# Adaptive-norm convolution and attention layers with dense and mixture-of-experts feed-forward

A Trainium2 kernel in Tile, and a series of changes to it. Each change is traced through the code, then its result is given.

The kernel runs 256 tokens of width 1024 through a layer with a depthwise convolution and a dense feed-forward, then a layer with attention and eight experts, with scale, shift and gate vectors made by `Ada` from the conditioning vector. Weights arrive mostly by DMAs from the sync queue into the `raw` slots; ScalarE and VectorE split most of them into high and low `F32R` halves, and `mm3` adds three TensorE products per block in PSUM. The eight PSUM banks are shared out as three of tag `mm`, four of `acc` and one of `side`. The convolution's taps are divided among VectorE, GpSimd with ScalarE, and TensorE. The scheduler derives every semaphore from the reads and writes of each tile, gives a tile its slot at its first write, and releases the slot after the tile's last accessor.

## The inputs

The reference program's inputs, by name, type and shape:

~~~text
x: float32 [1, 256, 1024]
c: float32 [1, 1024]
ada_w: float32 [2, 1024, 6144]
ada_b: float32 [2, 6144]
ln_g: float32 [2, 2, 1024]
ln_b: float32 [2, 2, 1024]
conv_in_w: float32 [1, 1024, 2048]
conv_in_b: float32 [1, 2048]
conv_dw_w: float32 [1, 31, 1024]
conv_dw_b: float32 [1, 1024]
conv_norm_g: float32 [1, 1024]
conv_norm_b: float32 [1, 1024]
conv_out_w: float32 [1, 1024, 1024]
conv_out_b: float32 [1, 1024]
kv_ada_w: float32 [1024, 2048]
kv_ada_b: float32 [2048]
w_kv: float32 [1024, 2048]
w_q: float32 [1, 1024, 1024]
w_o: float32 [1, 1024, 1024]
ffn_w13: float32 [1, 1024, 5632]
ffn_w2: float32 [1, 2816, 1024]
router_w: float32 [1, 1024, 8]
router_b: float32 [1, 8]
moe_w13: float32 [1, 8, 1024, 7168]
moe_w2: float32 [1, 8, 3584, 1024]
~~~

## The kernel

This version passes the check below. Parts that the changes do not touch are left out, as marked.

~~~python
import math
from contextlib import ExitStack
import numpy as np
import concourse.bass as bass
import concourse.tile as tile
from concourse import mybir
from concourse.masks import make_identity
from concourse._compat import with_exitstack
F32 = mybir.dt.float32
F32R = mybir.dt.float32r
I32 = mybir.dt.int32
U32 = mybir.dt.uint32
AF = mybir.ActivationFunctionType
ALU = mybir.AluOpType
AX = mybir.AxisListType
P = 128
D = 1024
KB = D // P
S = 256
NT = S // P
CK = 31
H = 16
DH = 64
FF = 2816
NE = 8
FE = 3584
CAP = 128
ALPHA = (2.0 * 2) ** 0.25
EPS = 1e-5
SLOPES = [2.0 ** (-8.0 * (h + 1) / H) for h in range(H)]
MASKED = 2.56e32
_INS = ["x", "c", "ada_w", "ada_b", "ln_g", "ln_b", "conv_in_w", "conv_in_b", "conv_dw_w", "conv_dw_b",
        "conv_norm_g", "conv_norm_b", "conv_out_w", "conv_out_b", "kv_ada_w", "kv_ada_b", "w_kv", "w_q",
        "w_o", "ffn_w13", "ffn_w2", "router_w", "router_b", "moe_w13", "moe_w2"]
CONV_VECTOR = (((0, 0, CK), (2, 0, CK)), ((4, 0, CK), (5, 14, CK), (7, 24, CK)))
LN_ADD = ((1, 1),)
CONV_POOL = ((1, 0, CK), (3, 0, CK), (5, 0, 14))
CONV_TENSOR = ((6, 0, CK), (7, 0, 24))
@with_exitstack
def build(ctx: ExitStack, tc: tile.TileContext, a: dict, dbg: dict | None = None):
    nc = tc.nc
    cpool = ctx.enter_context(tc.tile_pool(name="cpool", bufs=1))
    wraw = ctx.enter_context(tc.tile_pool(name="wraw", bufs=6))
    wsp = ctx.enter_context(tc.tile_pool(name="wsp", bufs=3))
    act = ctx.enter_context(tc.tile_pool(name="act", bufs=1))
    tmp = ctx.enter_context(tc.tile_pool(name="tmp", bufs=2))
    small = ctx.enter_context(tc.tile_pool(name="small", bufs=2))
    psum = ctx.enter_context(tc.tile_pool(name="psum", bufs=4, space=bass.MemoryType.PSUM))
    def dump(name, ap):
        if dbg is not None and name in dbg:
            nc.sync.dma_start(dbg[name], ap)
    def after(*ins):
        stack = ExitStack()
        for i in ins:
            stack.enter_context(tc.issue_after(i.ins))
        return stack
    def mmps(name):
        return psum.tile([P, 512], F32, tag="mm", name=name, bufs=3)
    def accps(name):
        return psum.tile([P, 512], F32, tag="acc", name=name)
    def sideps(name):
        return psum.tile([P, 512], F32, tag="side", name=name, bufs=1)
    crows = small.tile([KB, P], F32, tag="crows", name="crows", bufs=1)
    nc.sync.dma_start(crows[:], a["c"][0].rearrange("(k p) -> k p", p=P))
    dwrows = tmp.tile([124, 2, P], F32, tag="g32", name="dwrows")
    nc.scalar.dma_start(dwrows[:], a["conv_dw_w"][0].rearrange("j (k p) -> (j k) p", p=P)
                        .rearrange("(u r) p -> r u p", u=2))
    ident = cpool.tile([P, P], F32, name="ident")
    make_identity(nc, ident)
    ones = cpool.tile([P, P], F32, name="ones")
    nc.gpsimd.memset(ones[:], 1.0)
    eps = cpool.tile([P, 1], F32, name="eps")
    nc.gpsimd.memset(eps[:], EPS)
    ps = mmps("ps_c")
    nc.tensor.transpose(ps[:, :KB], crows[:], ident[:KB, :KB])
    cact = cpool.tile([P, KB], F32, name="cact")
    nc.scalar.activation(cact[:], ps[:, :KB], AF.Sigmoid)
    nc.vector.tensor_tensor(cact[:], cact[:], ps[:, :KB], op=ALU.mult)
    crep = cpool.tile([P, KB, 32], F32, name="crep")
    nc.vector.tensor_copy(crep[:], cact[:, :, None].to_broadcast([P, KB, 32]))
    rows = tmp.tile([104, P], F32, tag="h32", name="rows")
    off = 0
    for nm, n in (("conv_in_b", 16), ("conv_dw_b", 8), ("conv_norm_g", 8), ("conv_norm_b", 8), ("ln_g", 32),
                  ("ln_b", 32)):
        ap = a[nm]
        dims = " ".join(f"d{i}" for i in range(len(ap.shape)))
        nc.scalar.dma_start(rows[off:off + n, :], ap.rearrange(f"{dims} -> ({dims})").rearrange("(k p) -> k p", p=P))
        off += n
    dwT = cpool.tile([P, CK * KB], F32, name="dwT")
    ps = mmps("ps_dw")
    for u in range(2):
        nc.tensor.transpose(ps[:, u * 124:(u + 1) * 124], dwrows[:, u, :], ident[:124, :124])
    nc.vector.tensor_copy(dwT[:], ps[:, :248])
    C_IN_B, C_DW_B, C_NG, C_NB, C_LNG, C_LNB = 0, 16, 24, 32, 40, 72
    xtm = act.tile([P, NT, D], F32, tag="xtm", name="xtm")
    def columns():
        cols = cpool.tile([P, 104], F32, name="cols")
        ps = mmps("ps_cols")
        nc.tensor.transpose(ps[:, :104], rows[:], ident[:104, :104])
        nc.vector.tensor_copy(cols[:], ps[:, :104])
        return cols
    spare = {"cout1": ("ab", 2), "cout2": ("ab", 2), "cout3": ("big0", 1), "e2_0_256": ("cd", 4), "eu0_1024_0": ("cd", 4), "eu0_1024_1": ("xtm", 1)}
    def load(src, shape, name, parts=1):
        if name in spare:
            tag, bufs = spare.pop(name)
            t = act.tile([P] + list(shape), F32, tag=tag, name=name, bufs=bufs)
        else:
            t = wraw.tile([P] + list(shape), F32, tag="raw", name=name)
        n = shape[0] // parts
        for i in range(parts):
            last_load[:] = [nc.sync.dma_start(t[:, i * n:(i + 1) * n], src[:, i * n:(i + 1) * n])]
        return t
    last_load = []
    last_split, last_mm, last_norm, last_gt = [], [], [], []
    def split(raw, shape, name, spare=False, parts=1, gates=(), sub=None):
        if spare:
            hi, lo = [act.tile([P] + list(shape), F32R, tag="cd", name=f"{name}_{u}", bufs=4) for u in "hl"]
        else:
            hi = wsp.tile([P] + list(shape), F32R, tag="whi", name=name + "_h")
            lo = wsp.tile([P] + list(shape), F32R, tag="wlo", name=name + "_l")
        n = shape[0] // parts
        for i in range(parts):
            ks = slice(i * n, (i + 1) * n)
            with after(*(gates[i] if gates else ())):
                ia = nc.scalar.activation(hi[:, ks], raw[:, ks], AF.Copy)
                iv = (sub or nc.vector).tensor_tensor(lo[:, ks], raw[:, ks], hi[:, ks].bitcast(F32), op=ALU.subtract)
        last_split[:] = [ia, iv]
        return hi, lo
    def wtile(src, shape, name, spare=False, parts=1, gates=()):
        return split(load(src, shape, name, 1 if gates else parts), shape, name, spare, parts, gates)
    def mm3(out, l, r, start, stop):
        (lh, ll), (rh, rl) = l, r
        nc.tensor.matmul(out, lh, rh, start=start, stop=False)
        nc.tensor.matmul(out, ll, rh, start=False, stop=False)
        return nc.tensor.matmul(out, lh, rl, start=False, stop=stop)
    class Ada:
        def __init__(self, w, b, name):
            self.w, self.b, self.name, self.k, self.raw, self.sum = w, b, name, [0, 0], {}, {}
            self.ps = sideps(name + "_ps")
        def fetch(self, h, n=KB // 2):
            for q in range(self.k[h], min(KB // 2, self.k[h] + n)):
                if (h, q) not in self.raw:
                    self.raw[h, q] = load(self.w[q * 2 * P:(q + 1) * 2 * P, h * D:(h + 1) * D]
                                          .rearrange("(j p) n -> p j n", p=P), [2, D], f"{self.name}_w{h}{q}",
                                              2 if (self.name, h, q) == ("e00", 0, 3) else 1)
        def step(self, h, n=KB // 2):
            self.fetch(h, n)
            for q in range(self.k[h], min(KB // 2, self.k[h] + n)):
                raw = self.raw.pop((h, q))
                for j in range(2):
                    for g in range(4):
                        nc.tensor.matmul(self.ps[32 * g:32 * g + 32, h * 256:(h + 1) * 256], crep[:, 2 * q + j, :],
                                         raw[:, j, g * 256:(g + 1) * 256], start=(q == 0 and j == 0),
                                         stop=(q == KB // 2 - 1 and j == 1))
            self.k[h] = min(KB // 2, self.k[h] + n)
        def vstep(self, h, n=KB // 2):
            self.fetch(h, n)
            for q in range(self.k[h], min(KB // 2, self.k[h] + n)):
                raw = self.raw.pop((h, q))
                for j in range(2):
                    w, c = raw[:, j, :], cact[:, 2 * q + j:2 * q + j + 1]
                    if h not in self.sum:
                        self.sum[h] = tmp.tile([P, D], F32, tag="gm", name=f"{self.name}_s{h}"), q
                        nc.vector.tensor_scalar(self.sum[h][0][:], w, c, None, op0=ALU.mult)
                    else:
                        s = self.sum[h][0]
                        nc.vector.scalar_tensor_tensor(s[:], w, c, s[:], op0=ALU.mult, op1=ALU.add)
            self.k[h] = min(KB // 2, self.k[h] + n)
        def done(self, h):
            self.step(h)
            if h in self.sum:
                s, q = self.sum.pop(h)
                for g in range(4):
                    nc.tensor.matmul(self.ps[32 * g:32 * g + 32, h * 256:(h + 1) * 256], ones[:, :32],
                                     s[:, g * 256:(g + 1) * 256], start=(q == 0), stop=True)
            bias = tmp.tile([P, 256], F32, tag="adab", name=f"{self.name}_b{h}", bufs=2)
            nc.sync.dma_start(bias[:], self.b[h * D:(h + 1) * D].rearrange("(g n) -> g n", g=4)[:, None, :]
                              .to_broadcast([4, 32, 256]))
            e = small.tile([P, 256], F32, tag="adae", name=f"{self.name}_e{h}", bufs=2)
            nc.vector.tensor_tensor(e[:], self.ps[:, h * 256:(h + 1) * 256], bias[:], op=ALU.add)
            return e
    def ada_cols(e, name):
        c = small.tile([P, KB], F32, tag="adac", name=name + "_c", bufs=9)
        ps = mmps(name + "_tr")
        for m in range(2):
            nc.tensor.transpose(ps[:, m * P:(m + 1) * P], e[:, m * P:(m + 1) * P], ident[:])
        nc.vector.tensor_copy(c[:].rearrange("p (g m) -> p g m", g=4),
                              ps[:, :2 * P].rearrange("p (m g r) -> p g m r", m=2, g=4)[:, :, :, 0])
        return c
    def row_parts(e, name, bank=mmps):
        for g in range(4):
            ps = bank(f"{name}_ps{g}")
            gs = slice(32 * g, 32 * g + 1)
            nc.tensor.matmul(ps[:, :256], ones[gs, :], e[gs, :], start=True, stop=True)
            yield slice(g * 256, (g + 1) * 256), ps[:, :256]
    def gate_row(e, name, bank=mmps):
        r = act.tile([P, D], F32, tag="grow", name=name, bufs=1)
        for sl, ps in row_parts(e, name, bank):
            nc.scalar.activation(r[:, sl], ps, AF.Copy, bias=1.0)
        return r
    def row_bcast(src, name, tag="row", bufs=2):
        r = act.tile([P, D], F32, tag=tag, name=name, bufs=bufs)
        nc.sync.dma_start(r[:], src[None, :].to_broadcast([P, D]))
        return r
    def affine(sc, sh, ln, name):
        A = small.tile([P, KB], F32, tag="affA", name=name + "_A", bufs=4)
        B = small.tile([P, KB], F32, tag="affB", name=name + "_B", bufs=4)
        if ln is None:
            nc.vector.tensor_scalar(A[:], sc, 1.0, None, op0=ALU.add)
            nc.vector.tensor_copy(B[:], sh)
        else:
            g = cols[:, C_LNG + 8 * ln:C_LNG + 8 * ln + 8]
            b = cols[:, C_LNB + 8 * ln:C_LNB + 8 * ln + 8]
            nc.vector.scalar_tensor_tensor(A[:], sc, 1.0, g, op0=ALU.add, op1=ALU.mult)
            nc.vector.scalar_tensor_tensor(B[:], sc, 1.0, b, op0=ALU.add, op1=ALU.mult)
            nc.vector.tensor_tensor(B[:], B[:], sh, op=ALU.add)
        return A, B
    def pair8(name, tag, shape=(KB, S)):
        n = {"ab": 2, "cd": 4}[tag]
        return [act.tile([P] + list(shape), F32R, tag=tag, name=f"{name}_{u}", bufs=n) for u in "hl"]
    def to_dmajor(src, name):
        pss = [accps(f"{name}_tr{q}") for q in range(KB // 2)]
        for t in range(NT):
            for q in range(KB // 2):
                for j in range(2):
                    k = 2 * q + j
                    tr = nc.tensor.transpose(pss[q][:, j * S + t * P:j * S + (t + 1) * P],
                                             src[:, t, k * P:(k + 1) * P], ident[:])
        last_mm[:] = [tr]
        return pss
    def modulate(pss, aff, name, tag):
        (A, B), (hh, hl) = aff, pair8(name, tag)
        for q, ps in enumerate(pss):
            h32 = tmp.tile([P, 2, S], F32, tag="h32", name=f"{name}_f{q}")
            ks = slice(2 * q, 2 * q + 2)
            for j in range(2):
                k = 2 * q + j
                la = nc.scalar.activation(h32[:, j, :], ps[:, j * S:(j + 1) * S], AF.Identity,
                                          scale=A[:, k:k + 1], bias=B[:, k:k + 1])
            nc.vector.tensor_copy(hh[:, ks, :], h32[:])
            lv = nc.vector.tensor_tensor(hl[:, ks, :], h32[:], hh[:, ks, :].bitcast(F32), op=ALU.subtract)
        return (hh, hl), (la, lv)
    def rstd_of(var, name, n=1, out=None):
        w = small.tile([P, 3, n], F32, tag=f"lnw{n}", name=name + "_w")
        v, t, r = w[:, 0], w[:, 1], w[:, 2]
        nc.scalar.activation(t, var, AF.Sqrt, bias=eps[:, 0:1])
        nc.vector.tensor_scalar(v, var, EPS, -0.5, op0=ALU.add, op1=ALU.mult)
        nc.vector.reciprocal(r, t)
        if n == 1:
            nc.vector.scalar_tensor_tensor(t, r, v, r, op0=ALU.mult, op1=ALU.mult)
        else:
            nc.vector.tensor_tensor(t, r, r, op=ALU.mult)
            nc.vector.tensor_tensor(t, t, v, op=ALU.mult)
        to = r if out is None else out
        nc.vector.scalar_tensor_tensor(to, t, 1.5, r, op0=ALU.add, op1=ALU.mult)
        return to
    def post_ln(acc, G, XB, name):
        xhat = act.tile([P, NT, D], F32, tag="big0", name=name)
        for t in range(NT):
            st = small.tile([P, 2, 6], F32, tag="bnst", name=f"{name}_st{t}")
            for n in range(2):
                sl = slice(n * 512, (n + 1) * 512)
                nc.vector.tensor_tensor(xhat[:, t, sl], acc[t][n][:], G[:, sl], op=ALU.mult)
                (nc.vector if (t, n) in LN_ADD else nc.gpsimd).tensor_tensor(xhat[:, t, sl], xhat[:, t, sl],
                                                                            XB[:, t, sl], op=ALU.add)
                nc.vector.bn_stats(st[:, n, :], xhat[:, t, sl])
            mv = small.tile([P, 2], F32, tag="bnmv", name=f"{name}_mv{t}")
            nc.vector.bn_aggr(mv[:], st[:])
            r = rstd_of(mv[:, 1:2], f"{name}_{t}")
            h = D if t == NT - 1 else 0
            nmr = small.tile([P, 1], F32, tag="bnnm", name=f"{name}_nm{t}")
            if h < D:
                nc.vector.scalar_tensor_tensor(nmr[:], mv[:, 0:1], -1.0, r, op0=ALU.mult, op1=ALU.mult)
                nc.scalar.activation(xhat[:, t, h:], xhat[:, t, h:], AF.Identity, scale=r, bias=nmr[:])
            if h > 0:
                last_norm[:] = [nc.vector.tensor_scalar(xhat[:, t, :h], xhat[:, t, :h], mv[:, 0:1], r,
                                                        op0=ALU.subtract, op1=ALU.mult)]
        return xhat
    def ln_rows(ln):
        l, i = divmod(ln, 2)
        return row_bcast(a["ln_g"][l, i], f"lng{ln}"), row_bcast(a["ln_b"][l, i], f"lnb{ln}")
    def next_xb(xhat, rows, name):
        xb = act.tile([P, NT, D], F32, tag="xtm", name=name)
# ... lines 284 to 294 left out
    def rows_tm(acc, tiles, nrows):
        for t in range(NT):
            ts = slice(t * P, (t + 1) * P)
            for n in range(2):
                cs = slice(n * 512, (n + 1) * 512)
                for r0, (gh, gl, b0), (wh, wl) in tiles:
                    for j in range(2):
                        last_mm[:] = [mm3(acc[t][n][:], (gh[:, b0 + j, ts], gl[:, b0 + j, ts]), (wh[:, j, cs], wl[:, j, cs]),
                            r0 + j * P == 0, r0 + j * P == nrows - P)]
    def row_tile(w, r0, name, spare=False):
        return wtile(w[r0:r0 + 2 * P, :].rearrange("(k p) n -> p k n", p=P), [2, D], f"{name}{r0}", spare)
    def proj_tm(hT, w, name, behind=()):
        acc = [[accps(f"{name}_a{t}{n}") for n in range(2)] for t in range(NT)]
        tiles = [(q * 2 * P, (hT[0], hT[1], 2 * q), w[q] if isinstance(w, list) else row_tile(w, q * 2 * P, name))
                 for q in range(KB // 2)]
        for i, part in enumerate((tiles[:1], tiles[1:2], tiles[2:])):
            with after(*behind[i:i + 1]):
                rows_tm(acc, part, D)
        return acc
    def coltile(w, c0, width, q, name, parts=1, gates=()):
        if f"{name}_{q}" in early:
            return early.pop(f"{name}_{q}")
        n = 2048 // width
        return wtile(w[q * n * P:(q + 1) * n * P, c0:c0 + width].rearrange("(k p) n -> p k n", p=P), [n, width],
                     f"{name}_{q}", parts=parts, gates=gates)
    early = {}
    def colchunk(w, c0, width, name, lead=(), parts=1):
        return list(lead) + [coltile(w, c0, width, q, name, parts) for q in range(len(lead), KB * width // 2048)]
    def dmajor(ps, tiles, hT):
        k0 = 0
        for wh, wl in tiles:
            n = wh.shape[1]
            for f in range(2 * len(ps)):
                out = ps[f // 2][:, f % 2 * S:(f % 2 + 1) * S]
                fs = slice(f * P, (f + 1) * P)
                for k in range(n):
                    mm3(out, (wh[:, k, fs], wl[:, k, fs]), (hT[0][:, k0 + k, :], hT[1][:, k0 + k, :]),
                        k0 + k == 0 and f % 2 == 0, k0 + k == KB - 1 and f % 2 == 1)
            k0 += n
    aw, ab = a["ada_w"], a["ada_b"]
    def ada_group(l, g, name):
        return Ada(aw[l, :, g * 2048:(g + 1) * 2048], ab[l, g * 2048:(g + 1) * 2048], name)
    dgs = {}
    def tap_w(i, j):
        return dwT[:, j * KB + i:j * KB + i + 1]
    def conv_diag(i, u):
        dgs[i, u] = act.tile([P, 16, P], F32, tag="cd", name=f"dg{i}_{u}", bufs=4)
        for j in range(16 * u, min(dict((b, e) for b, _, e in CONV_TENSOR)[i], 16 * u + 16)):
            nc.scalar.activation(dgs[i, u][:, j % 16, :], ident[:], AF.Copy, scale=tap_w(i, j))
    for i, u in ((CONV_TENSOR[0][0], 0), (CONV_TENSOR[0][0], 1), (CONV_TENSOR[1][0], 0)):
        conv_diag(i, u)
    e00 = ada_group(0, 0, "e00")
    e00.step(1)
    e00.step(0, 1)
    nc.sync.dma_start(xtm[:], a["x"][0].rearrange("(t p) d -> p t d", p=P))
    cols = columns()
    xps = to_dmajor(xtm, "x")
    c00c = ada_cols(e00.done(1), "c00c")
    c00h = ada_cols(e00.done(0), "c00h")
    A, B = affine(c00c[:], c00h[:], None, "aff0")
    hT, behind = modulate(xps, (A, B), "h0", "ab")
    U = act.tile([P, KB, S + CK - 1], F32, tag="big0", name="U")
    nc.gpsimd.memset(U[:, :, 0:CK - 1], 0.0)
    dw = act.tile([P, KB, S], F32, tag="cd", name="dw", bufs=4)
    win = a["conv_in_w"][0]
    def conv_vector(grp):
        dst, ps = {}, [accps(f"cvv{i}") for i, _, _ in grp]
        for u, (i, j0, j1) in enumerate(grp):
            dst[i] = dw[:, i, :] if j0 == 0 else tmp.tile([P, S], F32, tag="g32", name=f"cp{i}")[:]
        for j in range(CK):
            for u, (i, j0, j1) in enumerate(grp):
                part = ps[u][:, :S]
                if j == j0:
                    nc.vector.tensor_scalar(part, U[:, i, j:j + S], tap_w(i, j),
                                            cols[:, C_DW_B + i:C_DW_B + i + 1] if j == 0 else None, op0=ALU.mult,
                                            **({"op1": ALU.add} if j == 0 else {}))
                elif j0 < j < j1:
                    nc.vector.scalar_tensor_tensor(part if j < j1 - 1 else dst[i], U[:, i, j:j + S], tap_w(i, j), part,
                                                   op0=ALU.mult, op1=ALU.add)
        return dst
    conv_last, conv_evac = [], []
    def conv_pool(i, j0, j1):
        nc.scalar.activation(dw[:, i, :], U[:, i, j0:j0 + S], AF.Identity, scale=tap_w(i, j0),
                             bias=cols[:, C_DW_B + i:C_DW_B + i + 1])
        for b0 in range(j0 + 1, j1, 4):
            pr = tmp.tile([P, 4, S], F32, tag="gm", name=f"pr{i}_{b0}")
            for j in range(b0, min(j1, b0 + 4)):
                ia = nc.scalar.activation(pr[:, j - b0, :], U[:, i, j:j + S], AF.Copy, scale=tap_w(i, j))
                iv = nc.gpsimd.tensor_tensor(dw[:, i, :], dw[:, i, :], pr[:, j - b0, :], op=ALU.add)
                conv_last[:] = [ia, iv]
    def conv_tensor(i, j0, j1):
        ps = mmps(f"cv{i}")
        for j in range(j0, j1):
            nc.tensor.matmul(ps[:, :S], dgs[i, j // 16][:, j % 16, :], U[:, i, j:j + S], start=(j == j0),
                             stop=(j == j1 - 1))
        conv_evac[:] = [nc.scalar.activation(dw[:, i, :], ps[:, :S], AF.Identity, bias=cols[:, C_DW_B + i:C_DW_B + i + 1])]
    for ch in range(4):
        with after(*(() if ch == 0 else behind)):
            wg = colchunk(win, D + ch * 256, 256, f"cig{ch}", parts=1 if ch else 2)
        ps = mmps(f"cgp{ch}")
        sg = tmp.tile([P, 2, S], F32, tag="h32", name=f"sg{ch}")
        dmajor([ps], wg, hT)
        for j in range(2):
            i = ch * 2 + j
            nc.scalar.activation(sg[:, j, :], ps[:, j * S:(j + 1) * S], AF.Sigmoid,
                                 bias=cols[:, C_IN_B + 8 + i:C_IN_B + 9 + i])
        with after(*behind):
            wa = colchunk(win, ch * 256, 256, f"cia{ch}")
        ps = mmps(f"cap{ch}")
        dmajor([ps], wa, hT)
        for j in range(2):
            i = ch * 2 + j
            nc.vector.scalar_tensor_tensor(U[:, i, CK - 1:], ps[:, j * S:(j + 1) * S],
                                           cols[:, C_IN_B + i:C_IN_B + i + 1], sg[:, j, :],
                                           op0=ALU.add, op1=ALU.mult)
    for i, j0, j1 in CONV_POOL:
        conv_pool(i, j0, j1)
    parts = {}
    for grp in CONV_VECTOR:
        parts.update(conv_vector(grp))
    with after(*last_load):
        bout = row_bcast(a["conv_out_b"][0], "bout")
        lnr = ln_rows(0)
    e01 = ada_group(0, 1, "e01")
    e01.step(0)
    e01.step(1, 2)
    conv_tensor(*CONV_TENSOR[0])
    conv_diag(CONV_TENSOR[1][0], 1)
    conv_tensor(*CONV_TENSOR[1])
    e01_0 = e01.done(0)
    for i, j0, j1 in (p for grp in CONV_VECTOR for p in grp):
        if j0:
            conv_last.append(nc.vector.tensor_tensor(dw[:, i, :], dw[:, i, :], parts[i], op=ALU.add))
    dump("U", U[:, :, CK - 1:])
    dump("dw", dw[:])
# ... lines 430 to 434 left out
    bst = small.tile([P, NT, KB // 2, 6], F32, tag="cnst", name="cn_st", bufs=1)
# ... lines 436 to 442 left out
    mv = small.tile([P, NT, 2], F32, tag="cnmv", name="cn_mv", bufs=1)
    for t in range(NT):
        nc.vector.bn_aggr(mv[:, t, :], bst[:, t])
    rn = small.tile([P, 2, NT], F32, tag="cnrn", name="cn_rn", bufs=1)
    rc = rstd_of(mv[:, :, 1], "cn", n=NT)
    dgm = tmp.tile([P, 2 * NT, P], F32, tag="g32", name="cn_dg")
# ... lines 449 to 469 left out
    for q in range(KB // 2):
# ... lines 471 to 474 left out
        z32 = tmp.tile([P, 2, S], F32, tag="h32", name=f"z{q}")
# ... lines 476 to 502 left out
    def ffn_up(c0, width, lead=()):
        nb = width // P
        gt = act.tile([P, 2, nb, S], F32R, tag="cd", name=f"gt{c0}", bufs=4)
# ... lines 506 to 510 left out
        for q, ps in enumerate(pss):
            ss.append(tmp.tile([P, 512], F32, tag="h32", name=f"s{c0}_{q}"))
# ... lines 513 to 516 left out
        for q, ps in enumerate(pss):
            g = tmp.tile([P, 512], F32, tag="g32", name=f"g{c0}_{q}")
# ... lines 519 to 523 left out
        return [(c0 + 2 * q * P, (gh, gl, 2 * q)) for q in range(nb // 2)]
    def ffn_down(parts):
        rows_tm(acc, [(r0, b0, row_tile(w2, r0, "f2_")) for r0, b0 in parts], FF)
    pend = []
# ... lines 528 to 572 left out
    qT = act.tile([P, KB, S], F32, tag="big0", name="qT")
    kT = act.tile([P, KB, S], F32, tag="cd", name="kT", bufs=4)
    V = act.tile([P, NT, D], F32, tag="cd", name="V", bufs=4)
# ... lines 576 to 591 left out
    SP = [(0, P), (P, P + S)]
    dist = act.tile([P, P + S], F32, tag="dist", name="dist")
# ... lines 594 to 599 left out
    def scores(hb, bank):
        sc = act.tile([P, 2, P + S], F32, tag="cd", name=f"sc{hb}", bufs=4)
        mx = small.tile([P, NT, 2], F32, tag="mx", name=f"mx{hb}")
        sm = small.tile([P, NT, 2], F32, tag="sm", name=f"sm{hb}")
# ... lines 604 to 631 left out
    for hb in range(KB):
        sc = scs.pop(hb)
        pso = mmps(f"pso{hb}")
        PT = tmp.tile([P, 2, S + P], F32, tag="gm", name=f"PT{hb}")
# ... lines 636 to 653 left out
    sel = cpool.tile([P, NE], F32, name="sel")
# ... lines 655 to 657 left out
    rw = act.tile([P, KB, 32], F32, tag="dist", name="rw")
    nc.gpsimd.memset(rw[:], 0.0)
    nc.sync.dma_start(rw[:, :, :NE], a["router_w"][0].rearrange("(k p) e -> p k e", p=P))
    rb = act.tile([P, NE], F32, tag="rb", name="rb")
    nc.sync.dma_start(rb[:], a["router_b"][0][None, :].to_broadcast([P, NE]))
    ioe = small.tile([P, CAP], F32, tag="ioe", name="ioe", bufs=1)
    nc.gpsimd.iota(ioe[:], pattern=[[1, CAP]], base=0, channel_multiplier=0, allow_small_or_imprecise_dtypes=True)
    tri = cpool.tile([P, P], F32, name="tri")
# ... lines 666 to 672 left out
    A, B = affine(c12c[:], c11h[:], 2, "aff3")
    psl = mmps("logits")
    for q, ps in enumerate(pss):
        h32 = tmp.tile([P, 2, S], F32, tag="h32", name=f"r_f{q}")
# ... lines 677 to 687 left out
    lgT = tmp.tile([P, S], F32, tag="g32", name="lgT")
# ... lines 689 to 697 left out
    lg = small.tile([P, NT, NE], F32, tag="lg", name="lg", bufs=1)
# ... lines 699 to 701 left out
    top = small.tile([P, NT, 8], F32, tag="top", name="top", bufs=1)
    tix = small.tile([P, NT, 8], U32, tag="tix", name="tix", bufs=1)
# ... lines 704 to 706 left out
    tif = small.tile([P, NT, 2], F32, tag="tif", name="tif", bufs=1)
    nc.vector.tensor_copy(tif[:], tix[:, :, 0:2])
    pick = small.tile([P, NT, 2, NE], F32, tag="pick", name="pick", bufs=1)
    nc.vector.tensor_tensor(pick[:], ioe[:, None, None, :NE].to_broadcast([P, NT, 2, NE]),
                            tif[:, :, :, None].to_broadcast([P, NT, 2, NE]), op=ALU.is_equal)
    M = small.tile([P, NT, NE], F32, tag="M", name="M", bufs=1)
# ... lines 713 to 717 left out
    m1 = small.tile([P, NT, NE], F32, tag="m1", name="m1", bufs=1)
    nc.vector.tensor_scalar(m1[:], M[:], -4096.0, 4096.0, op0=ALU.mult, op1=ALU.add)
    pos = small.tile([P, NT, NE], F32, tag="pos", name="pos", bufs=1)
    last_pos = nc.vector.tensor_tensor(pos[:], m1[:], psp[:, 0:2 * NE].rearrange("p (t e) -> p t e", t=NT), op=ALU.add)
    pos2 = small.tile([P, NT, NE], F32, tag="pos2", name="pos2", bufs=1)
    gates = small.tile([P, NT, NE], F32, tag="gates", name="gates", bufs=1)
    cmi = small.tile([P, 1], I32, tag="cmi", name="cmi", bufs=1)
    w01 = small.tile([P, 2, NT], F32, tag="w01", name="w01", bufs=1)
    nc.vector.tensor_tensor(w01[:, 1, :], top[:, :, 1], top[:, :, 0], op=ALU.subtract)
    nc.scalar.activation(w01[:, 1, :], w01[:, 1, :], AF.Exp)
    def route_rest():
        nc.vector.tensor_scalar(w01[:, 0, :], w01[:, 1, :], 1.0, None, op0=ALU.add)
        nc.vector.reciprocal(w01[:, 0, :], w01[:, 0, :])
        nc.vector.tensor_tensor(w01[:, 1, :], w01[:, 1, :], w01[:, 0, :], op=ALU.mult)
        for t in range(NT):
            nc.vector.tensor_scalar(gates[:, t, :], pick[:, t, 0, :], w01[:, 0, t:t + 1], None, op0=ALU.mult)
            nc.vector.scalar_tensor_tensor(gates[:, t, :], pick[:, t, 1, :], w01[:, 1, t:t + 1], gates[:, t, :],
                                           op0=ALU.mult, op1=ALU.add)
        nc.vector.tensor_scalar(pos2[:], pos[:], -float(CAP), None, op0=ALU.add)
        psn = mmps("cnt")
        nc.tensor.matmul(psn[:, 0:NE], ones[:], M[:, 0, :], start=True, stop=False)
        nc.tensor.matmul(psn[:, 0:NE], ones[:], M[:, 1, :], start=False, stop=True)
        cmax = small.tile([P, 1], F32, tag="cmax", name="cmax", bufs=1)
        nc.vector.tensor_reduce(cmax[:], psn[:, 0:NE], axis=AX.X, op=ALU.max)
        nc.vector.tensor_copy(cmi[:], cmax[:])
    e12_1 = e12.done(1)
    fine = []
    for nm in ("ln_g", "ln_b"):
        fine.append(tmp.tile([P, 256], F32, tag="adab", name=f"fin_{nm}", bufs=2))
        nc.sync.dma_start(fine[-1][0:P:32, :], a[nm][1, 1].rearrange("(g n) -> g n", g=4))
    class Gather:
        def __init__(self, e0, n, posx, name):
            self.n, self.name = n, name
            self.oneh = tmp.tile([P, NT, n, CAP], F32R, tag="oneh", name=name + "_P", bufs=1)
            for t in range(NT):
                for i in range(n):
                    self.last = nc.vector.tensor_scalar(self.oneh[:, t, i, :], ioe[:], posx[:, t, e0 + i:e0 + i + 1],
                                                        None, op0=ALU.is_equal)
            self.xe = [act.tile([P, 2, KB, CAP], F32R, tag="cd", name=f"{name}_x{i}", bufs=4) for i in range(n)]
            self.pt = [act.tile([P, S], F32R, tag="pt", name=f"{name}_pt{i}", bufs=4) for i in range(n)]
        def block(self, k, bank=mmps):
            n, w = self.n, self.n * CAP
            ps = bank(f"{self.name}_ps{k}")
            for t in range(NT):
                for u, src in enumerate((xgh, xgl)):
                    nc.tensor.matmul(ps[:, :w], src[:, t, k * P:(k + 1) * P],
                                     self.oneh[:, t].rearrange("p n c -> p (n c)"),
                                     start=(t == 0 and u == 0), stop=(t == NT - 1 and u == 1))
            x32 = tmp.tile([P, n, CAP], F32, tag="h32", name=f"{self.name}_f{k}")
            nc.scalar.activation(x32[:].rearrange("p n c -> p (n c)"), ps[:, :w], AF.Identity, scale=A[:, k:k + 1],
# ... lines 768 to 773 left out
        def transposes(self):
            for i in range(self.n):
                ps = sideps(f"{self.name}_pt{i}")
                for t in range(NT):
                    nc.tensor.transpose(ps[:, t * P:(t + 1) * P], self.oneh[:, t, i, :].bitcast(F32), ident[:])
                nc.scalar.activation(self.pt[i][:], ps[:, :S], AF.Copy)
        def result(self):
            return [(x[:, 0], x[:, 1], p) for x, p in zip(self.xe, self.pt)]
    def exp_up(e, j, xe, lead=()):
# ... lines 783 to 793 left out
        s = tmp.tile([P, 512], F32, tag="h32", name=f"es{e}_{j}")
        g = tmp.tile([P, 512], F32, tag="g32", name=f"eg{e}_{j}")
# ... lines 796 to 800 left out
        gt = tmp.tile([P, 2, 4, CAP], F32R, tag="gm", name=f"egt{e}_{j}")
# ... lines 802 to 808 left out
    def exp_down(e, j, gh, gl):
# ... lines 810 to 813 left out
        if e == NE - 1 and j == FE // 512 - 1:
            for n in range(2):
# ... lines 816 to 818 left out
                raw = wraw.tile([P, 4, 512], F32, tag="raw", name=name)
                hi = wsp.tile([P, 4, 512], F32R, tag="whi", name=name + "_h")
                lo = wsp.tile([P, 4, 512], F32R, tag="wlo", name=name + "_l")
# ... lines 822 to 841 left out
    def weigh(e):
        o = oacc.pop(e)
        om = act.tile([P, 2, 2, 512], F32R, tag="big0", name=f"om{e}")
        for n in range(2):
            ns = slice(n * 512, (n + 1) * 512)
            og = tmp.tile([P, 512], F32, tag="g32", name=f"og{e}_{n}")
            nc.vector.tensor_tensor(og[:], o[n][:], G12[:, ns], op=ALU.mult)
            nc.scalar.activation(om[:, n, 0, :], og[:], AF.Copy)
            nc.vector.tensor_tensor(om[:, n, 1, :], og[:], om[:, n, 0, :].bitcast(F32), op=ALU.subtract)
        return om
    def combine(e, om, pt, n):
        ns = slice(n * 512, (n + 1) * 512)
        for t in range(NT):
            ps = mmps(f"cb{e}_{n}{t}")
            nc.tensor.matmul(ps[:], pt[:, t * P:(t + 1) * P], om[:, n, 0, :], start=True, stop=False)
            nc.tensor.matmul(ps[:], pt[:, t * P:(t + 1) * P], om[:, n, 1, :], start=False, stop=True)
            onto(e, ps, t, ns)
    def onto(e, ps, t, ns):
        nc.vector.scalar_tensor_tensor(xb[:, t, ns], ps[:], gates[:, t, e:e + 1], xb[:, t, ns], op0=ALU.mult,
                                       op1=ALU.add)
    def finish(e, pt):
        o = oacc.pop(e)
        for n in range(2):
            ns = slice(n * 512, (n + 1) * 512)
            og = tmp.tile([P, 512], F32, tag="g32", name=f"og{e}_{n}")
            nc.vector.tensor_tensor(og[:], o[n][:], G12[:, ns], op=ALU.mult)
            for t in range(NT):
                ps = mmps(f"cb{e}_{n}{t}")
                nc.tensor.matmul(ps[:], pt[:, t * P:(t + 1) * P].bitcast(F32), og[:], start=True, stop=True)
                onto(e, ps, t, ns)
    def experts(posx, name, lead=None, first=None, fin=None):
        gat = Gather(0, 2, posx, f"{name}0")
        hot = gat.last
# ... lines 875 to 878 left out
        for e in range(NE):
            for j in range(FE // 512):
# ... lines 881 to 903 left out
                pend = nxt
                if e % 2 and e < NE - 1:
                    if j == 1:
                        with after(*last_gt[2:]):
                            gat = Gather(e + 1, 2, posx, f"{name}{e + 1}")
                    elif 2 <= j < 6:
                        gat.block(2 * j - 4)
                        gat.block(2 * j - 3)
                    elif j == 6:
                        gat.transposes()
                        xes += gat.result()
                if e == NE - 1 and j == 0 and fin is not None:
                    fin()
        exp_down(*pend)
        finish(NE - 1, xes[NE - 1][2])
    fin = []
    def fin_rows():
        for u, e in enumerate(fine):
            r = act.tile([P, D], F32, tag="row", name=f"fin{u}", bufs=2)
            for sl, ps in row_parts(e, f"fin{u}"):
                nc.scalar.activation(r[:, sl], ps, AF.Copy)
            fin.append(r)
    G12 = None
    def gate2():
        nonlocal G12
        G12 = gate_row(e12_1, "G12")
    def resid():
        nonlocal xb
        xb = next_xb(xh2, lnr, "xb3")
    experts(pos, "g", lead, {(0, 1): route_rest, (0, 4): gate2, (0, 5): resid}, fin_rows)
    g, b = fin
    mvf = small.tile([P, NT, 2], F32, tag="mvf", name="mvf", bufs=1)
    rf = small.tile([P, NT], F32, tag="rf", name="rf", bufs=1)
    xo = act.tile([P, NT, D], F32, tag="big0", name="xo")
    def final_norm(name):
        for t in range(NT):
            st = small.tile([P, 2, 6], F32, tag="bnst", name=f"{name}_st{t}")
            for n in range(2):
                nc.vector.bn_stats(st[:, n, :], xb[:, t, n * 512:(n + 1) * 512])
            nc.vector.bn_aggr(mvf[:, t, :], st[:])
        rstd_of(mvf[:, :, 1], name, NT, rf[:])
        for t in range(NT):
            for n in range(2):
                ns = slice(n * 512, (n + 1) * 512)
                nc.vector.scalar_tensor_tensor(xo[:, t, ns], xb[:, t, ns], mvf[:, t, 0:1], g[:, ns], op0=ALU.subtract,
                                               op1=ALU.mult)
# ... lines 950 to 960 left out
def kernel(**inputs):
# ... lines 962 to 968 left out
    for name in _INS:
        v = _np.ascontiguousarray(inputs[name])
        arrays[f"in_{name}_dram"] = v
        args[name] = nc.dram_tensor(f"in_{name}_dram", v.shape, _mybir.dt.from_np(v.dtype), kind="ExternalInput").ap()
    args["out"] = nc.dram_tensor("out_0_dram", (1, S, D), F32, kind="ExternalOutput").ap()
# ... lines 974 to 978 left out
~~~

## The check

Each version is built for the chip and then run in the instruction-level simulator with its race detector on. The run must end, and the outputs must be finite and agree with the reference within bounds. A version can fail by a data race (a PSUM bank conflict among them), a semaphore race, a deadlock, NaN or inf, wrong values, a read of memory that it has not written, or a refusal by the build. The simulator fills memory that was never written with NaN and refuses most reads of bytes that still belong to an earlier tile. Tile gives a tile its slot at its first write; tiles of one tag take their slots in the order in which the code first writes them, while other ready work may be reordered; a deadlock over slots is found when the kernel is built.

## Change 1, to the kernel above

~~~diff
--- before.py
+++ after.py
@@ -918,11 +918,8 @@
         finish(NE - 1, xes[NE - 1][2])
     fin = []
     def fin_rows():
-        for u, e in enumerate(fine):
-            r = act.tile([P, D], F32, tag="row", name=f"fin{u}", bufs=2)
-            for sl, ps in row_parts(e, f"fin{u}"):
-                nc.scalar.activation(r[:, sl], ps, AF.Copy)
-            fin.append(r)
+        fin.append(row_bcast(a["ln_g"][1, 1], "fin_g"))
+        fin.append(row_bcast(a["ln_b"][1, 1], "fin_b"))
     G12 = None
     def gate2():
         nonlocal G12
~~~

The change fills the final layer-norm rows by two broadcast loads through `row_bcast` instead of `row_parts` matmuls and ScalarE copies from `fine`, whose loads remain. Two things are to be checked: whether the `row` slots taken by `fin_g` and `fin_b` have had their last read by earlier holders before the loads land, and whether the `adab` slots of the now unread `fine` tiles are released cleanly.

`row_bcast` defaults to `tag="row", bufs=2` in pool `act`, and the removed lines asked for two tiles of that tag, pool and count at the same call. So `fin()` still makes two first writes of `row`, at `e == NE - 1 and j == 0`. The printed reader of the earlier rows, `next_xb(xh2, lnr, "xb3")` in `resid`, is keyed `(0, 5)`, in front of it. Each load carries a wait on its slot's release, which depends on all accessors of the old holder, and those come from earlier code that needs nothing from `fin_g` or `fin_b`. Each load then fills all 128 rows and 1024 columns, and `g, b = fin` unpacks two entries in that order.

Each `fine` tile has one accessor now, the DMA into `fine[-1][0:P:32, :]`. Its release waits for that write alone. Four of its 128 rows are written and no row is read, so unwritten memory is never consumed. No printed line asks for an `adab` tile after these two, and a later one would wait for that write alone.

Verdict: it passes the check.

Result: the version passed the check.

## Change 2, on top of change 1

~~~diff
--- before.py
+++ after.py
@@ -69,8 +69,6 @@
     make_identity(nc, ident)
     ones = cpool.tile([P, P], F32, name="ones")
     nc.gpsimd.memset(ones[:], 1.0)
-    eps = cpool.tile([P, 1], F32, name="eps")
-    nc.gpsimd.memset(eps[:], EPS)
     ps = mmps("ps_c")
     nc.tensor.transpose(ps[:, :KB], crows[:], ident[:KB, :KB])
     cact = cpool.tile([P, KB], F32, name="cact")
@@ -243,16 +241,18 @@
     def rstd_of(var, name, n=1, out=None):
         w = small.tile([P, 3, n], F32, tag=f"lnw{n}", name=name + "_w")
         v, t, r = w[:, 0], w[:, 1], w[:, 2]
-        nc.scalar.activation(t, var, AF.Sqrt, bias=eps[:, 0:1])
-        nc.vector.tensor_scalar(v, var, EPS, -0.5, op0=ALU.add, op1=ALU.mult)
-        nc.vector.reciprocal(r, t)
-        if n == 1:
-            nc.vector.scalar_tensor_tensor(t, r, v, r, op0=ALU.mult, op1=ALU.mult)
-        else:
-            nc.vector.tensor_tensor(t, r, r, op=ALU.mult)
-            nc.vector.tensor_tensor(t, t, v, op=ALU.mult)
-        to = r if out is None else out
-        nc.vector.scalar_tensor_tensor(to, t, 1.5, r, op0=ALU.add, op1=ALU.mult)
+        nc.vector.tensor_scalar(v, var, EPS, None, op0=ALU.add)
+        nc.vector.tensor_scalar(t.bitcast(I32), v.bitcast(I32), 1, None, op0=ALU.arith_shift_right)
+        nc.vector.tensor_scalar(r.bitcast(I32), t.bitcast(I32), -1, 0x5F3759DF, op0=ALU.mult, op1=ALU.add)
+        nc.vector.tensor_scalar(v, v, -0.5, None, op0=ALU.mult)
+        for i in range(3):
+            if n == 1:
+                nc.vector.scalar_tensor_tensor(t, r, v, r, op0=ALU.mult, op1=ALU.mult)
+            else:
+                nc.vector.tensor_tensor(t, r, r, op=ALU.mult)
+                nc.vector.tensor_tensor(t, t, v, op=ALU.mult)
+            to = r if out is None or i < 2 else out
+            nc.vector.scalar_tensor_tensor(to, t, 1.5, r, op0=ALU.add, op1=ALU.mult)
         return to
     def post_ln(acc, G, XB, name):
         xhat = act.tile([P, NT, D], F32, tag="big0", name=name)
@@ -741,10 +741,6 @@
         nc.vector.tensor_reduce(cmax[:], psn[:, 0:NE], axis=AX.X, op=ALU.max)
         nc.vector.tensor_copy(cmi[:], cmax[:])
     e12_1 = e12.done(1)
-    fine = []
-    for nm in ("ln_g", "ln_b"):
-        fine.append(tmp.tile([P, 256], F32, tag="adab", name=f"fin_{nm}", bufs=2))
-        nc.sync.dma_start(fine[-1][0:P:32, :], a[nm][1, 1].rearrange("(g n) -> g n", g=4))
     class Gather:
         def __init__(self, e0, n, posx, name):
             self.n, self.name = n, name
~~~

The change computes `rstd_of` on VectorE from an integer-bit seed and three Newton steps, and removes `eps` and the `fine` tiles with their loads. Two things are to be checked: whether the shift, multiply and add on the `I32` views give a seed that three steps bring within bounds, and whether no remaining code reads `eps` or `fine`.

`v` holds `var + EPS`, which is positive, so `arith_shift_right` by 1 equals a logical shift; the Trainium skill ("DVE: scalar operands, raw-bit mode, write accounting and state across instructions") calls logical shifts exact on the 32-bit lane. The next line multiplies by -1 and adds `0x5F3759DF` in fp32, and the Trainium skill ("VectorE: DVE Perf Modes") puts exactness at integers below 2^24. Here `t` is below 2^30, the constant and the sum below 2^31, so the roundings lose at most 32 + 64 + 64 = 160 units, 1.9e-5 of a 2^23 mantissa.

The seed formula itself is within 3.44 percent. A step `r(1.5 + r·v·r)` takes an error e to about 1.5e²: 1.8e-3, 4.7e-6, then 3e-11, below fp32 spacing. `to` becomes `out` only at `i == 2`, so the earlier steps stay in `r`.

The one printed reader of `eps` was `bias=eps[:, 0:1]` in the deleted `Sqrt` line; the constant `EPS` stays. `fin_rows` already appends two `row_bcast` rows, and no printed line names `fine`.

Verdict: it passes the check.

Result: the version passed the check.

## Change 3, to the kernel above

~~~diff
--- before.py
+++ after.py
@@ -33,6 +33,7 @@
         "conv_norm_g", "conv_norm_b", "conv_out_w", "conv_out_b", "kv_ada_w", "kv_ada_b", "w_kv", "w_q",
         "w_o", "ffn_w13", "ffn_w2", "router_w", "router_b", "moe_w13", "moe_w2"]
 CONV_VECTOR = (((0, 0, CK), (2, 0, CK)), ((4, 0, CK), (5, 14, CK), (7, 24, CK)))
+FIRST = 3
 LN_ADD = ((1, 1),)
 CONV_POOL = ((1, 0, CK), (3, 0, CK), (5, 0, 14))
 CONV_TENSOR = ((6, 0, CK), (7, 0, 24))
@@ -142,7 +143,7 @@
                 if (h, q) not in self.raw:
                     self.raw[h, q] = load(self.w[q * 2 * P:(q + 1) * 2 * P, h * D:(h + 1) * D]
                                           .rearrange("(j p) n -> p j n", p=P), [2, D], f"{self.name}_w{h}{q}",
-                                              2 if (self.name, h, q) == ("e00", 0, 3) else 1)
+                                              2 if (self.name, q) == ("e00", 3) else 1)
         def step(self, h, n=KB // 2):
             self.fetch(h, n)
             for q in range(self.k[h], min(KB // 2, self.k[h] + n)):
@@ -235,8 +236,8 @@
             ks = slice(2 * q, 2 * q + 2)
             for j in range(2):
                 k = 2 * q + j
-                la = nc.scalar.activation(h32[:, j, :], ps[:, j * S:(j + 1) * S], AF.Identity,
-                                          scale=A[:, k:k + 1], bias=B[:, k:k + 1])
+                la = nc.scalar.activation(h32[:, j, :], ps[:, j * S:(j + 1) * S], AF.Copy if B is None else AF.Identity,
+                                          scale=A[:, k:k + 1], **({} if B is None else {"bias": B[:, k:k + 1]}))
             nc.vector.tensor_copy(hh[:, ks, :], h32[:])
             lv = nc.vector.tensor_tensor(hl[:, ks, :], h32[:], hh[:, ks, :].bitcast(F32), op=ALU.subtract)
         return (hh, hl), (la, lv)
@@ -341,22 +342,48 @@
         dgs[i, u] = act.tile([P, 16, P], F32, tag="cd", name=f"dg{i}_{u}", bufs=4)
         for j in range(16 * u, min(dict((b, e) for b, _, e in CONV_TENSOR)[i], 16 * u + 16)):
             nc.scalar.activation(dgs[i, u][:, j % 16, :], ident[:], AF.Copy, scale=tap_w(i, j))
-    for i, u in ((CONV_TENSOR[0][0], 0), (CONV_TENSOR[0][0], 1), (CONV_TENSOR[1][0], 0)):
-        conv_diag(i, u)
+    win = a["conv_in_w"][0]
+    def in_cols(t):
+        return (D if t % 2 == 0 else 0) + t // 2 * 256
     e00 = ada_group(0, 0, "e00")
+    e00.step(1, 3)
+    nc.sync.dma_start(xtm[:], a["x"][0].rearrange("(t p) d -> p t d", p=P))
     e00.step(1)
-    e00.step(0, 1)
-    nc.sync.dma_start(xtm[:], a["x"][0].rearrange("(t p) d -> p t d", p=P))
     cols = columns()
     xps = to_dmajor(xtm, "x")
     c00c = ada_cols(e00.done(1), "c00c")
+    A = small.tile([P, KB], F32, tag="affA", name="aff0_A", bufs=4)
+    nc.vector.tensor_scalar(A[:], c00c[:], 1.0, None, op0=ALU.add)
+    hs, _ = modulate(xps, (A, None), "hs0", "cd")
+    wfirst, psfirst = [], []
+    for t in range(FIRST):
+        wfirst += colchunk(win, in_cols(t), 256, f"ci{t}", parts=1 if t else 2)
+        psfirst.append(mmps(f"cip{t}"))
+        dmajor([psfirst[-1]], wfirst[-1:], hs)
+    for i, u in ((CONV_TENSOR[0][0], 0), (CONV_TENSOR[0][0], 1), (CONV_TENSOR[1][0], 0)):
+        conv_diag(i, u)
     c00h = ada_cols(e00.done(0), "c00h")
-    A, B = affine(c00c[:], c00h[:], None, "aff0")
-    hT, behind = modulate(xps, (A, B), "h0", "ab")
+    hT, behind = modulate(xps, (A, c00h), "h0", "ab")
+    shp = small.tile([P, KB, 2], F32R, tag="shp", name="shp", bufs=1)
+    nc.vector.tensor_copy(shp[:, :, 0], c00h[:])
+    nc.vector.tensor_tensor(shp[:, :, 1], c00h[:], shp[:, :, 0].bitcast(F32), op=ALU.subtract)
+    pssh = sideps("shw")
+    for t, (wh, wl) in enumerate(wfirst):
+        for f in range(2):
+            c = (2 * t + f) * 2
+            for k in range(KB):
+                for u, w in enumerate((wh, wl)):
+                    nc.tensor.matmul(pssh[:, c:c + 2], w[:, k, f * P:(f + 1) * P], shp[:, k, :],
+                                     start=(t == f == k == u == 0),
+                                     stop=(t == FIRST - 1 and f == 1 and k == KB - 1 and u == 1))
+    cin = small.tile([P, FIRST, 2], F32, tag="cin", name="cin", bufs=1)
+    nc.vector.tensor_reduce(cin[:], pssh[:, :FIRST * 4].rearrange("p (t f u) -> p t f u", f=2, u=2), axis=AX.X, op=ALU.add)
+    for t in range(FIRST):
+        b0 = C_IN_B + in_cols(t) // P
+        nc.vector.tensor_tensor(cin[:, t, :], cin[:, t, :], cols[:, b0:b0 + 2], op=ALU.add)
     U = act.tile([P, KB, S + CK - 1], F32, tag="big0", name="U")
     nc.gpsimd.memset(U[:, :, 0:CK - 1], 0.0)
     dw = act.tile([P, KB, S], F32, tag="cd", name="dw", bufs=4)
-    win = a["conv_in_w"][0]
     def conv_vector(grp):
         dst, ps = {}, [accps(f"cvv{i}") for i, _, _ in grp]
         for u, (i, j0, j1) in enumerate(grp):
@@ -388,24 +415,23 @@
             nc.tensor.matmul(ps[:, :S], dgs[i, j // 16][:, j % 16, :], U[:, i, j:j + S], start=(j == j0),
                              stop=(j == j1 - 1))
         conv_evac[:] = [nc.scalar.activation(dw[:, i, :], ps[:, :S], AF.Identity, bias=cols[:, C_DW_B + i:C_DW_B + i + 1])]
+    def in_tile(t):
+        b0 = C_IN_B + in_cols(t) // P
+        if t < FIRST:
+            return psfirst[t], [cin[:, t, f:f + 1] for f in range(2)]
+        with after(*behind):
+            w = colchunk(win, in_cols(t), 256, f"ci{t}")
+        ps = mmps(f"cip{t}")
+        dmajor([ps], w, hT)
+        return ps, [cols[:, b0 + f:b0 + f + 1] for f in range(2)]
     for ch in range(4):
-        with after(*(() if ch == 0 else behind)):
-            wg = colchunk(win, D + ch * 256, 256, f"cig{ch}", parts=1 if ch else 2)
-        ps = mmps(f"cgp{ch}")
+        ps, bias = in_tile(2 * ch)
         sg = tmp.tile([P, 2, S], F32, tag="h32", name=f"sg{ch}")
-        dmajor([ps], wg, hT)
         for j in range(2):
-            i = ch * 2 + j
-            nc.scalar.activation(sg[:, j, :], ps[:, j * S:(j + 1) * S], AF.Sigmoid,
-                                 bias=cols[:, C_IN_B + 8 + i:C_IN_B + 9 + i])
-        with after(*behind):
-            wa = colchunk(win, ch * 256, 256, f"cia{ch}")
-        ps = mmps(f"cap{ch}")
-        dmajor([ps], wa, hT)
+            nc.scalar.activation(sg[:, j, :], ps[:, j * S:(j + 1) * S], AF.Sigmoid, bias=bias[j])
+        ps, bias = in_tile(2 * ch + 1)
         for j in range(2):
-            i = ch * 2 + j
-            nc.vector.scalar_tensor_tensor(U[:, i, CK - 1:], ps[:, j * S:(j + 1) * S],
-                                           cols[:, C_IN_B + i:C_IN_B + i + 1], sg[:, j, :],
+            nc.vector.scalar_tensor_tensor(U[:, ch * 2 + j, CK - 1:], ps[:, j * S:(j + 1) * S], bias[j], sg[:, j, :],
                                            op0=ALU.add, op1=ALU.mult)
     for i, j0, j1 in CONV_POOL:
         conv_pool(i, j0, j1)
~~~

The change runs the first three input-projection tiles on scaled but unshifted `hs`, before the shift `c00h` is ready, and adds the shift's product later through `cin`. Two things are to be checked: whether `ada_cols` for `c00h` can get an `mm` bank while `psfirst` holds banks until `cin` exists, and whether the `cd` slots suffice for `hs`, the `dgs` tiles and `dw` in first-write order.

`mmps` has `bufs=3`. With `FIRST = 3` the early loop appends `mmps(f"cip{t}")` three times, and `dmajor` writes each, so `cip0`, `cip1` and `cip2` hold all three banks. The next request is `ps = mmps(name + "_tr")` inside `c00h = ada_cols(e00.done(0), "c00h")`, a fourth tile whose first write is a transpose.

The three banks are read only in the `ch` loop: `cip0` and `cip2` by the `Sigmoid` activations, `cip1` by the `scalar_tensor_tensor`. For `t < FIRST`, `in_tile` gives each of these a bias column of `cin`. `cin` is reduced from `pssh`, which multiplies by `shp`, which is copied from `c00h`, which is copied out of the transposes' bank. The transpose waits for a bank, the bank for its reader, the reader for `cin`, and `cin` for the transpose; no bank is free.

Tag `cd` has four slots. `hs` takes two, `dg6_0` and `dg6_1` two; `dg7_0` and `dw` follow into those of `hs`, freed by the third early `dmajor`, which needs no `c00h`. The circle over `mm` alone stops the build.

Verdict: it deadlocks.

Result: the version deadlocked.

~~~text
DeadlockException: Deadlock detected!
Tile rw_4848 (needed by I-4849, InstMemset from kernel.py::685) is waiting for a slot of tag 'dist' of pool 'act' (bufs=1); all of that tag's slots are held by dist_4224.
Tile cout3_1354 (needed by I-1355, InstDMACopy from kernel.py::112) is waiting for a slot of tag 'big0' of pool 'act' (bufs=1); all of that tag's slots are held by U_604.
Tile lnb0_1199 (needed by I-1200, InstDMACopy from kernel.py::204) is waiting for a slot of tag 'row' of pool 'act' (bufs=2); all of that tag's slots are held by bout_1195, lng0_1197.
Tile c00h_tr_473 (needed by I-474, InstMatmult from kernel.py::187) is waiting for a slot of tag 'mm' of pool 'psum' (bufs=3); all of that tag's slots are held by cip0_218, cip1_273, cip2_328.
[cut]
~~~
